# A change to a kernel

A Trainium2 kernel in raw Bass. Each change is traced through the code before it is run; then its result is given, and at the end why.

## The inputs

From the reference program:

~~~python
D_MODEL = 2048
BATCH = 1
SEQ = 512
DEPTH = 1
DEC_BATCH = 8
DEC_SEQ = 8
PAST_LEN = 2048
PAGE_SIZE = 128
A_WINDOWS = (128, 512, 2048)
A_DILATIONS = (1, 4, 16)
A_GROUPS = 3
A_HEADS = 8
A_HEAD_DIM = 128
A_WIDTH = A_HEADS * A_HEAD_DIM
A_QBLOCK = 128
ATT_SCALE = A_HEAD_DIM ** -0.5
SSM_D_INNER = D_MODEL
SSM_HEAD_DIM = 64
SSM_HEADS = SSM_D_INNER // SSM_HEAD_DIM
SSM_GROUPS = 8
SSM_D_STATE = 128
SSM_CONV_W = 4
SSM_CHUNK = 128
SSM_CONV_DIM = SSM_D_INNER + 2 * SSM_GROUPS * SSM_D_STATE
QKV_WIDTH = A_GROUPS * A_WIDTH
IN_SPLITS = (QKV_WIDTH, QKV_WIDTH, QKV_WIDTH, A_WIDTH, SSM_D_INNER, SSM_CONV_DIM, SSM_HEADS, D_MODEL, D_MODEL)
IN_WIDTH = sum(IN_SPLITS)
NORM_EPS = 1e-6
kernel_name = "hybrid_dilated_attn_ssd_step"
_drawn_inputs = setup_inputs
def setup_inputs(seed: int = 0) -> dict:
    key = jax.random.key(seed)
    ks = jax.random.split(key, 24)
    f32 = jnp.float32
    def nrm(k, shape, s):
        return jax.random.normal(k, shape, f32) * s
    wb = [min(w, PAST_LEN) for w in A_WINDOWS]
    kv_shape = lambda n: (DEPTH, DEC_BATCH, n, 2, A_HEADS, A_HEAD_DIM)
    dt0 = jnp.exp(jax.random.uniform(ks[15], (DEPTH, SSM_HEADS), f32, np.log(1e-3), np.log(1e-1)))
    return {
        "x_prompt": nrm(ks[0], (BATCH, SEQ, D_MODEL), 1.0),
        "x_sample": nrm(ks[1], (DEC_BATCH, DEC_SEQ, D_MODEL), 1.0),
        "cache_a_w128": nrm(ks[2], kv_shape(wb[0]), 1.0),
        "cache_a_w512": nrm(ks[3], kv_shape(wb[1]), 1.0),
        "cache_a_w2048": nrm(ks[4], kv_shape(wb[2]), 1.0),
        "state_conv": nrm(ks[5], (DEPTH, DEC_BATCH, SSM_CONV_W - 1, SSM_CONV_DIM), 1.0),
        "state_ssm": nrm(ks[6], (DEPTH, DEC_BATCH, SSM_HEADS, SSM_HEAD_DIM, SSM_D_STATE), 0.1),
        "c_prompt": nrm(ks[7], (BATCH, D_MODEL), 1.0),
        "c_sample": nrm(ks[8], (DEC_BATCH, D_MODEL), 1.0),
        "w_ada": nrm(ks[9], (DEPTH, D_MODEL, 3 * D_MODEL), 0.2 * D_MODEL ** -0.5),
        "b_ada": nrm(ks[10], (DEPTH, 3 * D_MODEL), 0.01),
        "g_pre": 1.0 + nrm(ks[11], (DEPTH, D_MODEL), 0.05),
        "g_post": 1.0 + nrm(ks[12], (DEPTH, D_MODEL), 0.05),
        "w_in": nrm(ks[13], (DEPTH, D_MODEL, IN_WIDTH), D_MODEL ** -0.5),
        "conv_w": nrm(ks[14], (DEPTH, SSM_CONV_W, SSM_CONV_DIM), SSM_CONV_W ** -0.5),
        "conv_b": nrm(ks[16], (DEPTH, SSM_CONV_DIM), 0.01),
        "dt_bias": dt0 + jnp.log(-jnp.expm1(-dt0)),
        "a_log": jnp.log(jax.random.uniform(ks[17], (DEPTH, SSM_HEADS), f32, 1.0, 16.0)),
        "d_skip": 1.0 + nrm(ks[18], (DEPTH, SSM_HEADS), 0.05),
        "g_ssm": 1.0 + nrm(ks[19], (DEPTH, SSM_D_INNER), 0.05),
        "w_o_a": nrm(ks[20], (DEPTH, A_WIDTH, D_MODEL), A_WIDTH ** -0.5),
        "w_o_b": nrm(ks[21], (DEPTH, SSM_D_INNER, D_MODEL), SSM_D_INNER ** -0.5),
        "w_o": nrm(ks[22], (DEPTH, D_MODEL, D_MODEL), D_MODEL ** -0.5),
    }
def setup_inputs(seed=0):
    import zlib
    import numpy as np
    out = dict(_drawn_inputs(seed))
    spreads = {}
    factors = {'g_post': 8.0, 'conv_b': 3.402, 'd_skip': 8.0, 'g_ssm': 8.0, 'w_o_a': 4.46}
    for name, (base, spread) in spreads.items():
        noise = np.random.default_rng([zlib.crc32(name.encode()), seed]).standard_normal(out[name].shape)
        drawn = base * np.exp(spread * noise) if base else spread * noise
        out[name] = __import__('jax').numpy.asarray(drawn.astype(out[name].dtype))
    for name, factor in factors.items():
        out[name] = (out[name] * factor).astype(out[name].dtype)
    return out
~~~

## The kernel

This version passes the check below. Parts that the changes do not touch are left out, as marked.

~~~python
from contextlib import ExitStack
import concourse.bass as bass
from concourse import mybir
F32 = mybir.dt.float32
F32R = mybir.dt.float32r
ACT = mybir.ActivationFunctionType
ALU = mybir.AluOpType
AX = mybir.AxisListType.X
ds = bass.ds
P = 128
D = 2048
KT = D // P
SEQ = 512
NB = 8
NT = 8
SAMP = NB * NT
TOK = SEQ + SAMP
NSEQ = 1 + NB
GROUPS = ((128, 1), (512, 4), (2048, 16))
H = 8
E = 128
AW = H * E
# ... lines 23 to 28 left out
SH = 32
# ... lines 30 to 33 left out
HALF = TOK // 2
# ... lines 35 to 40 left out
def shape_constants():
# ... lines 42 to 59 left out
    causal = (i[:, None] <= i[None, :]).astype(np.float32)
# ... lines 61 to 67 left out
class Mem:
    def __init__(self, nc, ctx):
        self.nc, self.ctx = nc, ctx
        self.sems = []
# ... lines 72 to 75 left out
    def sem(self, name):
# ... lines 77 to 79 left out
        self.sems.append(self.nc.alloc_semaphore(name=name))
# ... lines 81 to 88 left out
UNITS = ([("q", g, h) for g in (2, 1, 0) for h in range(H)]
# ... lines 90 to 97 left out
A0, B0, O0 = NU1, NU1 + KT, NU1 + 2 * KT
UNITS += [(kind, 0, n) for kind in "ABO" for n in range(KT)]
NU = len(UNITS)
KINDS = [kind for kind, _, _ in UNITS]
# ... lines 102 to 104 left out
KA = AW // P
# ... lines 106 to 111 left out
SLOT_OF = {entry: NADA + i if i else NADA - 2 for i, entry in enumerate(STREAM)}
ENTRY = {s: entry for entry, s in SLOT_OF.items()}
ENTRY.update({s: ("a", n) for n, s in enumerate(ADA_SLOT)})
SLOT, BEFORE, LOADS = [], [], []
# ... lines 116 to 174 left out
SPLIT_OA, SPLIT_Y, SPLIT_M = KT, KT + KA, 2 * KT + KA
# ... lines 176 to 184 left out
def phase_all(nc, A, S):
    with ExitStack() as ctx:
        m = Mem(nc, ctx)
        ident, vec = m.sb("ident_sb", [P, P]), m.sb("vec", [P, 240])
# ... lines 189 to 192 left out
        ev = m.sb("ev", [P, 2, TOK])
        fold = m.sb("fold", [P, SAMP])
        small = m.sb("small", [P, 40])
        causal, ones = m.sb("causal_sb", [P, P]), m.sb("ones_m", [P, P])
        side = m.sb("side", [P, 18432])
        acc = [m.ps(f"acc{i}", (P, 2, 512)) for i in range(2)]
        ps_t, ps_w, ps_s = m.ps("ps_t"), m.ps("ps_w"), m.ps("ps_s", (P, 1024))
# ... lines 200 to 297 left out
        def hT_loads(g, k):
            return sum(1 for gg in range(g + 1) for kk in range(4) if (gg, kk) <= (g, k) and hT_buf(gg, kk) == hT_buf(g, k))
        def h0T(g, k):
            i = hT_buf(g, k)
            return (xa_free if g == SG - 1 else spare)[:, 512 + 512 * i:1024 + 512 * i] if i else side[:, 7936:8448]
        X, Y, Z = (ps_t, ps_w), ps_s[:, 0:512], ps_s[:, 512:1024]
        outs = [side[:, D * t:D * (t + 1)] for t in range(5)]
        gpost, gateP, gateS = (side[:, D * i:D * (i + 1)] for i in (5, 6, 7))
        xT = ([raw[:, i, :, :].rearrange("p k n -> p (k n)") for i in range(3)]
# ... lines 307 to 314 stand in the diff
        w_in, ra_in = sems("w_in0", "w_in1", "w_in2"), sems("ra_in0", "ra_in1", "ra_in2")
        c_act, c_t, v_t, set_up, pool_set = sems("c_act", "c_t", "v_t", "set_up", "pool_set")
        part_c, part_t = sems("part_c", "part_t")
        ada_used, sq_done, root_done, rstd_done, x_scaled = sems("ada_used", "sq_done", "root_done", "rstd_done", "x_scaled")
        mod_done, h_t, h_m, h_f, a_in, a_hi, a_lo = *sems("mod_done", "h_t", "h_m", "h_f"), sems("a_in0", "a_in1", "a_in2", "a_in3"), *sems("a_hi", "a_lo")
        gate_d, gate_out = sems("gate_d", "gate_out")
        hi, lo, used, evac = sems("hi_done", "lo_done", "mm_done", "evac_done")
        stored = sems("stored0", "stored1")
        tok_t, tok_c, tok_out = sems("tok_t", "tok_c", "tok_out")
        smp_t, smp_c, smp_out = sems("smp_t", "smp_c", "smp_out")
        q_in, d_in, n_in, nq_in = sems("q_in0", "q_in1"), sems("d_in0", "d_in1"), *sems("n_in", "nq_in")
        d_mul, d_sum, n_mul, n_sum = sems("d_mul", "d_sum", "n_mul", "n_sum")
        sm_m, sm_x, sm_e, sm_w = sems("sm_m", "sm_x", "sm_e", "sm_w")
        o_add, fold_t, zd_in, os_g, os_out = sems("o_add", "fold_t", "zd_in", "os_g", "os_out")
        qk_in, va_in, za_in, oa_out = sems("qk_in", "va_in", "za_in", "oa_out")
        at_sc, at_m, at_x, at_e, at_i, at_pt, at_pc, at_o, at_on, at_ot, at_g = sems(
            "at_sc", "at_m", "at_x", "at_e", "at_i", "at_pt", "at_pc", "at_o", "at_on", "at_ot", "at_g")
        copied = m.sem("copied")
        dt_d, dt_a, dt_t, dt_c, cs_out = sems("dt_d", "dt_a", "dt_t", "dt_c", "cs_out")
        st_in, ev_s, cv, xa_s = sems("st_in", "ev_s", "cv", "xa_s")
        sel_t, sel_c, conv_out, tt, xd, bt = sems("sel_t", "sel_c", "conv_out", "tt", "xd", "bt")
        csr_in, dd, d4, de, el, e4 = sems("csr_in0", "csr_in1"), *sems("dd", "d4", "de", "el", "e4")
        cb_t, cb_m, md, cs, xe, yt, stt, yd, sd = sems("cb_t", "cb_m", "md", "cs", "xe", "yt", "stt", "yd", "sd")
        hT_in, h0_in = sems("hT_in0", "hT_in1", "hT_in2"), sems("h0_in0", "h0_in1")
        bm, sn_m, sn_t, sn_a, s_out = sems("bm", "sn_m", "sn_t", "sn_a", "s_out")
# ... lines 340 to 346 stand in the diff
        outp = [A["p_kv128"][0, 0], A["p_kv512"][0, 0], A["p_kv2048"][0, 0]]
        STEPS = 4 * H * 5
        def step_of(half):
            j = half - ATT0
            return (j // 20, j % 20 // 5, j % 5) if 0 <= j < STEPS else None
        def back_of(half):
            j = half - ATT0
            return ((j - 5) // 20, (j - 5) % 20 // 5) if 5 <= j <= STEPS + 4 and j % 5 == 1 else None
# ... lines 355 to 360 stand in the diff
            elif KINDS[u] == "B":
                eng.wait_ge(mr_d, 2 * (u - B0) + 1)
            else:
                eng.wait_ge(evac, EVACS[u])
        @block.sync
        def _(sp):
            def slot_free(s):
# ... lines 368 to 371 left out
                if kind == "u":
                    sp.wait_ge(lo, n + 1)
                    if KINDS[n] == "A":
                        sp.wait_ge(ma_d, n - A0 + 1)
# ... lines 376 to 395 left out
            sp.dma_start(crow[0:1, :], A["c_prompt"]).then_inc(c_in, 16)
            sp.dma_start(crow[1:NSEQ, :], A["c_sample"]).then_inc(c_in, 16)
            sp.dma_start(ident[:, :], A["ident"]).then_inc(c_in, 16)
            r = 0
            for name in ("b_ada", "g_pre", "g_ssm", "conv_b"):
                src = A[name].rearrange("a (r p) -> (a r) p", p=P)
                sp.dma_start(vrows[r:r + src.shape[0], :], src).then_inc(v_in, 16)
                r += src.shape[0]
# ... lines 404 to 411 left out
            sp.dma_start(causal[:, :], A["causal"]).then_inc(const_in, 16)
# ... lines 413 to 589 left out
            def out_loads(half):
# ... lines 591 to 596 left out
                if half == 2 * A0 - 3:
                    sp.wait_ge(used, A0)
# ... lines 599 to 601 left out
                for k in range(KA):
                    if half == 2 * A0 + 2 + 2 * k:
# ... lines 604 to 611 left out
                for n in range(KT):
                    if half == 2 * (B0 + n) - 1:
                        sp.wait_ge(used, B0)
                        sp.wait_ge(stored[(A0 + n) % 2], 16 * STORES[(A0 + n) % 2][A0 + n])
# ... lines 616 to 619 left out
                if half == 2 * O0 + 1:
                    sp.wait_ge(a_lo, SPLIT_M + KT)
                    sp.wait_ge(gate_out, 16)
                    sp.dma_start(gpost, A["g_post"][0:1, :].to_broadcast((P, D))).then_inc(fin_in, 16)
                    sp.dma_start(gateP, S["gate"][0:1, :].to_broadcast((P, D))).then_inc(fin_in, 16)
                    for b in range(NB):
                        sp.dma_start(gateS[b * NT:(b + 1) * NT, :], S["gate"][b + 1:b + 2, :].to_broadcast((NT, D))).then_inc(fin_in, 16)
            def seen(u):
                lag = 8 if u < BLOCK0 else 6 if u < A0 + 2 else 2 if u < A0 + 4 else 4
                return max(0, 2 * min(u, NGATE + 2) - 4, 2 * u - lag)
            for u in range(NU + 4):
                if 0 < u < NU:
# ... lines 632 to 639 left out
                for half in range(seen(u), seen(u + 1)):
# ... lines 641 to 643 left out
                    decode_loads(half)
                    attention_loads(half)
                    dt_loads(half)
                    for g in range(SG):
                        if half == 2 * UNIT["x", g, 0]:
                            state_rows(g)
# ... lines 650 to 666 stand in the diff
            sp.wait_ge(p_out, SG * 32)
        @block.gpsimd
        def _(pool):
            nc.gpsimd.memset(eps, EPS).then_inc(pool_set, 1)
            nc.gpsimd.memset(ones[:, :], 1.0).then_inc(pool_set, 1)
            pieces = [(gi, row, n, b) for b in range(NB) for gi, row, n in
                      [(2, 204 * i, 204) for i in range(10)] + [(1, 168 * i, 168) for i in range(3)] + [(0, 0, 120)]]
            def copy(gi, row, n, b):
                src = cache[gi][b:b + 1, NT + row:NT + row + n, :, :, :].rearrange("b s k h e -> (b s k h e)")
                dst = newbuf[gi][b:b + 1, row:row + n, :, :, :].rearrange("b s k h e -> (b s k h e)")
                pool.dma_start(dst.rearrange("(q x) -> q x", q=16), src.rearrange("(q x) -> q x", q=16)).then_inc(copied, 16)
            def ssm(g, o):
                if o == 4:
# ... lines 680 to 683 left out
                    nc.gpsimd.tensor_tensor(Bm, Bt[0:SAMP, 0, :].unsqueeze(1).broadcast_to((SAMP, NB, P)),
                                            owner.unsqueeze(2).broadcast_to((SAMP, NB, P)), ALU.mult).then_inc(bm, 1)
                    pool.wait_ge(bm, g + 1)
                if o in (6, 12):
# ... lines 688 to 690 left out
                    for hh in range(2):
                        rows = slice(64 * hh, 64 * hh + 64)
                        nc.gpsimd.tensor_tensor(h0(g, j)[rows, :, :], h0(g, j)[rows, :, :],
                                                ElS[rows, 2 * j + hh, NT - 1:SAMP:NT].unsqueeze(2).broadcast_to((64, NB, P)),
                                                ALU.mult).then_inc(sn_m, 1)
                    pool.wait_ge(sn_m, 4 * g + 2 * j + 2)
            def weights_low(u):
                cols = unit_cols(u)[1]
# ... lines 699 to 702 left out
                nc.gpsimd.tensor_tensor(wl[:, u % 2, 0:kt, 0:cols], raw[:, SLOT[s], 0:kt, 0:cols],
                                        wh[:, u % 2, 0:kt, 0:cols].bitcast(F32), ALU.subtract).then_inc(lo, 1)
            sent = 0
            weights_low(0)
            for u in range(NU):
                if u + 1 < NU:
                    weights_low(u + 1)
                if 1 <= u < 11 or 85 <= u < A0 or B0 <= u:
                    if sent < len(pieces):
                        copy(*pieces[sent])
                        sent += 1
                for half in (2 * u, 2 * u + 1):
                    for g, o in ssm_steps(half):
                        if o in (4, 6, 12):
# ... lines 717 to 722 stand in the diff
            for t in range(4):
                act_e.dma_start(x[:, t, :], A["x_prompt"][0, t * P:(t + 1) * P, :]).then_inc(x_in, 16)
            act_e.dma_start(x[0:SAMP, 4, :], A["x_sample"].rearrange("b t d -> (b t) d")).then_inc(x_in, 16)
            act_e.wait_ge(c_in, 48)
            nc.scalar.activation(cact, crow, ACT.Silu).then_inc(c_act, 1)
            act_e.wait_ge(x_in, 80)
            act_e.wait_ge(c_t, 1)
            for t in range(5):
                n = P if t < 4 else SAMP
                if t:
                    act_e.wait_ge(sq_done, t)
                nc.scalar.activation(sq[0:n, :], x[0:n, t, :], ACT.Square, accum_out=ssq[0:n, t:t + 1]).then_inc(sq_done, 1)
            act_e.wait_ge(sq_done, 5)
# ... lines 736 to 742 stand in the diff
                s, cols, kt = SLOT_OF["u", u], unit_cols(u)[1], depth(u)
                act_e.wait_ge(w_in[SLOT[s]], 16 * (LOADS[s]))
                if u >= 2:
                    act_e.wait_ge(used, u - 1)
                nc.scalar.activation(wh[:, u % 2, 0:kt, 0:cols], raw[:, SLOT[s], 0:kt, 0:cols], ACT.Copy).then_inc(hi, 1)
            def store_rows(u):
# ... lines 749 to 753 left out
                nc.scalar.activation(tokst[:, 0:4, :], ps_t[:, :].rearrange("p (t e) -> p t e", e=E), ACT.Copy).then_inc(tok_c, 1)
# ... lines 755 to 757 left out
                if kind == "v":
                    cols = slice(gi * AW + h * E, gi * AW + (h + 1) * E)
                    act_e.dma_start(S["kvtok"][:, cols].rearrange("(t p) e -> p t e", p=P), tokst[:, 0:4, :]).then_inc(tok_out, 16)
            def store_samples(u):
# ... lines 762 to 766 left out
                nc.scalar.activation(tokst[0:SAMP, 4, :], ps_t[0:SAMP, 0:E], ACT.Copy).then_inc(smp_c, 1)
# ... lines 768 to 772 left out
            def ev_free(u):
# ... lines 774 to 784 left out
                elif kind == "O":
                    act_e.wait_ge(o_t, n + 1)
            def store_unit(u):
                c, (col, cols) = u % 2, unit_cols(u)
                kind, g, n = UNITS[u]
                act_e.wait_ge(used, u + 1)
                banks = acc[c][0:cols, :, 0:HALF]
# ... lines 792 to 830 left out
            def softmax(half):
                if half == VALS0 - 1:
                    for t in range(NT):
# ... lines 834 to 836 left out
                        nc.scalar.activation(sc[:, t, :, :], sc[:, t, :, :], ACT.Exp, bias=dst8[:, 0, t:t + 1], scale=SCALE,
                                             accum_out=dst8[:, 2, t:t + 1]).then_inc(sm_e, 1)
                if half == NEWS0 + 7:
                    act_e.wait_ge(sm_x, 3)
                    nc.scalar.activation(fin[:, 9, :], fin[:, 9, :], ACT.Exp, scale=SCALE).then_inc(sm_e, 1)
                    for t in range(NT):
                        act_e.wait_ge(sm_e, NT + 1 + t)
                        nc.scalar.activation(snf[:, t, :], snf[:, t, :], ACT.Exp, bias=fin[:, 3, t:t + 1], scale=SCALE,
                                             accum_out=fin[:, 2, t:t + 1]).then_inc(sm_e, 1)
# ... lines 846 to 853 left out
            def ssm(g, o):
# ... lines 855 to 864 left out
                for i in {2: (0,), 3: (1, 2), 4: (3, 4)}.get(o, ()):
# ... lines 866 to 869 left out
                    nc.scalar.activation(Bt[0:n, i, :], X[i % 2][0:n, 2 * P:3 * P], ACT.Copy).then_inc(bt, 1)
# ... lines 871 to 887 left out
                if o == 17:
                    act_e.wait_ge(st_t, g + 1)
                    nc.scalar.activation(Sout, Y[:, 0:2 * P].rearrange("p (j n) -> p j n", j=2), ACT.Copy).then_inc(st_c, 1)
# ... lines 891 to 893 left out
                    nc.scalar.activation(ysq, yT, ACT.Square).then_inc(ysq_d, 1)
                if o == 18:
                    act_e.wait_ge(ss_t, g + 1)
                    for half, bank in enumerate((Y, Z)):
                        nc.scalar.activation(rst[:, half * HALF:(half + 1) * HALF], bank[:, 0:HALF], ACT.Sqrt,
                                             bias=eps, scale=1.0 / (2 * P)).then_inc(rt, 1)
                if o == 20:
                    act_e.wait_ge(yr, 2 * g + 2)
                    for j in range(2):
                        nc.scalar.activation(ysq[:, j, :], yT[:, j, :], ACT.Copy, scale=vec[:, 64 + 2 * g + j:65 + 2 * g + j]).then_inc(yn, 1)
            def split_oa():
                act_e.wait_ge(used, A0)
                for k in range(KA):
                    act_e.wait_ge(a_in[k % 4], 16 * (k // 4 + 1))
                    src = xa2[:, 0, k, :] if k < 4 else oL[:, k, :].bitcast(F32)
                    nc.scalar.activation(oH[:, k, :], src, ACT.Copy).then_inc(a_hi, 1)
            def split_y(k):
                act_e.wait_ge(a_in[k % 4], 16 * (k // 4 + 3))
                if k >= KA:
                    act_e.wait_ge(used, B0)
                nc.scalar.activation(y_high(k), y_raw(k), ACT.Copy).then_inc(a_hi, 1)
            def split_m(n):
# ... lines 916 to 930 stand in the diff
                if u + 1 < NU:
                    high(u + 1)
                if u and u - 1 in HEAD_ROWS:
                    store_rows(u - 1)
                if KINDS[u - 1] == "A":
                    store_a(u - 1 - A0)
                if u == O0:
# ... lines 938 to 944 left out
                for k in range(KA):
                    if u == A0 + 2 + k:
                        split_y(k)
                if u == B0:
# ... lines 949 to 951 left out
                    store_unit(u)
                if u and u - 1 in LAST_ROWS:
                    store_samples(u - 1)
                attention(2 * u + 1)
                softmax(2 * u + 1)
# ... lines 957 to 968 stand in the diff
        def _(pe):
            ps_h = [a[:, :, :].rearrange("p a n -> p (a n)") for a in acc]
            pe.wait_ge(c_act, 1)
            for k in range(KT):
                mm = nc.tensor.transpose(ps_t[:, k * NSEQ:(k + 1) * NSEQ], cact[:, k * P:(k + 1) * P], ident[0:NSEQ, 0:NSEQ])
            mm.then_inc(c_t, 1)
            pe.wait_ge(set_up, 2)
            def vectors():
                pe.wait_ge(v_in, 80)
                nc.tensor.transpose(ps_w[:, 0:112], vrows, ident[0:112, 0:112])
                nc.tensor.transpose(ps_w[:, 128:256], cwrows, ident[:, :]).then_inc(v_t, 1)
            def partial_sums(src, n):
                for k in range(KT):
                    q = 32 * (k % 4)
                    mm = nc.tensor.matmul(ps_s[q:q + 32, (n % 2) * 512:(n % 2) * 512 + P], c32[:, k, :], raw[:, SLOT[src], k, :],
                                          start=(k < 4), stop=(k >= KT - 4))
                mm.then_inc(ada_used, 1)
# ... lines 986 to 991 left out
            def feature_sums(n):
# ... lines 993 to 997 left out
                nc.tensor.matmul((ps_t, ps_w)[n % 2][:, 0:NSEQ], part[:, n % 2, :], pick, start=True, stop=True).then_inc(part_t, 1)
            def columns(k):
                if k >= 2:
                    pe.wait_ge(h_f, k - 1)
                for t in range(5):
                    n = P if t < 4 else SAMP
                    mm = nc.tensor.transpose(ps_h[k % 2][:, t * P:t * P + n], x[0:n, t, k * P:(k + 1) * P], ident[0:n, 0:n])
                mm.then_inc(h_t, 1)
# ... lines 1006 to 1024 left out
            def gate_rows(n):
# ... lines 1026 to 1028 left out
                nc.tensor.matmul(ps_w[0:NSEQ, 0:P], pick, part[:, n % 2, :], start=True, stop=True).then_inc(part_t, 1)
            def multiply(u, half):
                c, cols, kt, kind = u % 2, unit_cols(u)[1], depth(u), KINDS[u]
                if half == 0:
                    pe.wait_ge(lo, u + 1)
                    if u >= 2:
# ... lines 1035 to 1043 stand in the diff
                    nc.tensor.matmul(out, wh[:, c, k, 0:cols], low, start=False, stop=False)
                    mm = nc.tensor.matmul(out, wl[:, c, k, 0:cols], high, start=False, stop=(k == kt - 1))
                if half == 1:
                    mm.then_inc(used, 1)
            def token_rows(u):
                n = HEAD_ROWS.index(u)
                pe.wait_ge(evac, EVACS[u])
                pe.wait_ge(smp_c, sum(1 for v in LAST_ROWS if v < u))
                for t in range(4):
                    mm = nc.tensor.transpose(ps_t[:, t * P:(t + 1) * P], ev[:, u % 2, t * P:(t + 1) * P], ident[:, :])
                mm.then_inc(tok_t, 1)
            def sample_rows(u):
# ... lines 1056 to 1060 left out
                nc.tensor.transpose(ps_t[0:SAMP, 0:P], ev[:, u % 2, SEQ:TOK], ident[:, :]).then_inc(smp_t, 1)
            def attention(half):
                if back := back_of(half):
                    n = 4 * back[0] + back[1]
                    pe.wait_ge(at_on, n + 1)
                    nc.tensor.transpose(ps_w[:, 2 * P:3 * P], oN, ident[:, :]).then_inc(at_ot, 1)
                if at := step_of(half):
                    h, r, step = at
                    n = 4 * h + r
                    if step == 0:
# ... lines 1071 to 1074 left out
                        nc.tensor.matmul(ps_s[:, 0:512], qk[:, 0, r:SEQ:4], qk[:, 3, :], start=True, stop=True)
                        nc.tensor.matmul(ps_s[:, 512:640], qk[:, 1, r:SEQ:4], qk[:, 4, r:SEQ:4], start=True, stop=True)
                        nc.tensor.matmul(ps_s[:, 640:768], qk[:, 2, r:SEQ:4], qk[:, 5, r:SEQ:4], start=True,
                                         stop=True).then_inc(at_sc, 1)
                    if step == 2:
                        pe.wait_ge(at_e, n + 1)
                        for y in range(6):
                            mm = nc.tensor.transpose(ps_s[:, y * P:(y + 1) * P], prow[:, y * P:(y + 1) * P], ident[:, :])
                        mm.then_inc(at_pt, 1)
                    if step == 4:
# ... lines 1085 to 1089 left out
                        for y in range(6):
                            vt = y if y < 4 else (4 + r if y == 4 else 8 + r)
                            mm = nc.tensor.matmul(ps_w[:, P:2 * P], pT[:, y, :], vP[:, vt, :], start=(y == 0), stop=(y == 5))
                        mm.then_inc(at_o, 1)
            def fold_halves():
                pe.wait_ge(o_add, 5)
                for t in range(NT):
                    mm = nc.tensor.matmul(ps_t[:, t * SAMP:(t + 1) * SAMP], og[:, 0, t, :], fold[:, :], start=True, stop=True)
                mm.then_inc(fold_t, 1)
            def dt_columns():
                pe.wait_ge(dt_d, 5)
                pe.wait_ge(at_pc, 4 * H)
                for c, t0, n in SORDER:
                    mm = nc.tensor.transpose(Y[0:n, c * SH:(c + 1) * SH], dtv[:, t0:t0 + n], ident[0:SH, 0:SH])
                for c, t0, n in SORDER:
                    mm = nc.tensor.transpose(Z[0:n, c * SH:(c + 1) * SH], csv[:, t0:t0 + n], ident[0:SH, 0:SH])
                mm.then_inc(dt_t, 1)
            def columns_of(g, i):
# ... lines 1108 to 1115 left out
                for q in range(3):
                    mm = nc.tensor.transpose(X[i % 2][0:n, q * P:(q + 1) * P], xa[:, q, t0:t0 + n], ident[:, :])
# ... lines 1118 to 1127 left out
            def outputs(g, i):
# ... lines 1129 to 1142 left out
                for h in range(4):
                    out = Y[64 * (h % 2):64 * (h % 2) + 64, (h // 2) * P:(h // 2) * P + n]
                    mm = nc.tensor.matmul(out, xdt[0:n, i, h, :], dec[0:n, h, 0:n], start=True, stop=(i < 2))
                    if i >= 2:
                        mm = nc.tensor.matmul(out, St[:, h * 64:(h + 1) * 64], Cs[:, h, :], start=False, stop=True)
                if i < 4:
                    j = i // 2
                    pe.wait_ge(hT_in[hT_buf(g, i)], 16 * hT_loads(g, i))
                    for b4 in range(4):
                        b = 4 * (i % 2) + b4
                        mm = nc.tensor.matmul(Y[:, 2 * P + j * SAMP + b * NT:2 * P + j * SAMP + (b + 1) * NT], h0T(g, i)[:, b4 * P:(b4 + 1) * P],
# ... lines 1154 to 1174 left out
            def ssm(g, o):
                if o == 2:
# ... lines 1177 to 1181 left out
                    for q in range(4):
                        mm = nc.tensor.transpose(X[1][0:27, q * P:(q + 1) * P], sel[:, q, :], ident[:, :])
                    mm.then_inc(sel_t, 1)
                    pe.wait_ge(xa_s, g + 1)
                for i in {2: (0,), 3: (1, 2), 4: (3, 4)}.get(o, ()):
# ... lines 1187 to 1193 left out
                if o == 17:
                    pe.wait_ge(yd, 10 * g + 10)
                    pe.wait_ge(sd, 7 * g + 7)
                    for j in range(2):
                        mm = nc.tensor.transpose(Y[:, j * P:(j + 1) * P], St[:, j * P:(j + 1) * P], ident[:, :])
                    mm.then_inc(st_t, 1)
                if o == 18:
# ... lines 1201 to 1204 left out
                    for half, bank in enumerate((Y, Z)):
                        for j in range(2):
                            mm = nc.tensor.matmul(bank[:, 0:HALF], ones[:, :], ysq[:, j, half * HALF:(half + 1) * HALF],
                                                  start=(j == 0), stop=(j == 1))
                    mm.then_inc(ss_t, 1)
            def back(v):
                u = O0 + v
# ... lines 1212 to 1226 stand in the diff
                    token_rows(u - 1)
                attention(2 * u)
                if 2 <= u <= NGATE + 1:
                    gate_rows(u - 2)
                for g, o in ssm_steps(2 * u):
# ... lines 1232 to 1245 left out
                if u > O0:
                    back(u - 1 - O0)
            back(KT - 1)
        @block.vector
        def _(dve):
            TT, TS, TR = nc.vector.tensor_tensor, nc.vector.tensor_scalar, nc.vector.tensor_reduce
            STT, TC = nc.vector.scalar_tensor_tensor, nc.vector.tensor_copy
# ... lines 1253 to 1255 left out
            nc.vector.tensor_copy(c32[:, :, 0:NSEQ], ps_t[:, 0:KT * NSEQ].rearrange("p (k s) -> p k s", s=NSEQ)).then_inc(set_up, 1)
            TT(pick, ident[:, 0:NSEQ], ident[:, 32:32 + NSEQ], ALU.add).then_inc(set_up, 1)
            for q in (2, 3):
                dve.wait_ge(set_up, q + 1)
                TT(pick, pick, ident[:, 32 * q:32 * q + NSEQ], ALU.add).then_inc(set_up, 1)
            TT(fold[:, :], ident[:, 0:SAMP], ident[:, SAMP:P], ALU.add).then_inc(set_up, 1)
            dve.wait_ge(v_t, 1)
            TC(vec[:, 0:112], ps_w[:, 0:112]).then_inc(set_up, 1)
            TC(vec[:, 112:240], ps_w[:, 128:256]).then_inc(set_up, 1)
            dve.wait_ge(set_up, 8)
            TS(b1, vec[:, KT:2 * KT], 1.0, None, ALU.add).then_inc(set_up, 1)
            dve.wait_ge(set_up, 9)
            def partials(n):
# ... lines 1269 to 1271 left out
                nc.vector.tensor_copy(part[:, n % 2, :], ps_s[:, (n % 2) * 512:(n % 2) * 512 + P]).then_inc(part_c, 1)
            def modulate(n):
                k = n // 2
                dve.wait_ge(part_t, n + 1)
                src = (ps_t, ps_w)[n % 2][:, 0:NSEQ]
# ... lines 1277 to 1493 left out
            def conv(g, q):
# ... lines 1495 to 1498 left out
                es, smp = extS[:, q % 2], ev[:, c, SEQ:TOK].rearrange("p (b t) -> p b t", t=NT)
# ... lines 1500 to 1536 left out
            def weighted(g, i):
# ... lines 1538 to 1551 left out
                if i:
                    after(dve, stt, 4 * g + i - 1)
                    dst = xde
                else:
                    after(dve, sn_t, 4 * g)
                    dst = xds
# ... lines 1558 to 1583 left out
            def ssm(g, o):
# ... lines 1585 to 1608 left out
                if o == 15:
                    dve.wait_ge(yz, 6 * g + 4)
                    dve.wait_ge(yd, 10 * g + 2)
                    TT(yT[:, :, SEQ:TOK], yT[:, :, SEQ:TOK], yo, ALU.add).then_inc(yz, 1)
# ... lines 1613 to 1617 left out
                if o == 19:
# ... lines 1619 to 1621 left out
                    TT(yT, yT, rst.unsqueeze(1).broadcast_to((P, 2, TOK)), ALU.mult).then_inc(yr, 1)
            def gate_a(n):
                u = A0 + n
# ... lines 1625 to 1627 left out
                dve.wait_ge(ra_in[SLOT[s]], 16 * sum(1 for v in range(A0, u + 1) if SLOT[SLOT_OF["u", v]] == SLOT[s]))
                if n >= 2:
                    dve.wait_ge(stored[c], 16 * STORES[c][u - 2])
                TT(ev[:, c, :].rearrange("p (a n) -> p a n", a=2), acc[c][:, :, 0:HALF],
                   ra.rearrange("p (a n) -> p a n", a=2), ALU.mult).then_inc(ma_d, 1)
            def gate_b(n):
                u = B0 + n
# ... lines 1635 to 1637 left out
                if n < 2:
                    dve.wait_ge(stored[c], 16 * STORES[c][A0 + KT - 2 + n])
                else:
                    dve.wait_ge(mr_d, 2 * n - 2)
                TT(ev[:, c, :].rearrange("p (a n) -> p a n", a=2), acc[c][:, :, 0:HALF],
                   rbs[:, n % KA, :].rearrange("p (a n) -> p a n", a=2), ALU.mult).then_inc(mr_d, 1)
                dve.wait_ge(mr_d, 2 * n + 1)
                TT(mix[:, n, :], mix[:, n, :], ev[:, c, :], ALU.add).then_inc(mr_d, 1)
            def low_m(n):
                dve.wait_ge(a_hi, SPLIT_M + n + 1)
                TT(hL[:, n, :], mix[:, n, :], hH[:, n, :].bitcast(F32), ALU.subtract).then_inc(a_lo, 1)
            def low_oa(k):
                dve.wait_ge(a_hi, SPLIT_OA + k + 1)
                src = xa2[:, 0, k, :] if k < 4 else oL[:, k, :].bitcast(F32)
                TT(oL[:, k, :], src, oH[:, k, :].bitcast(F32), ALU.subtract).then_inc(a_lo, 1)
            def low_y(k):
                dve.wait_ge(a_hi, SPLIT_Y + k + 1)
                TT(y_low(k), y_raw(k), y_high(k).bitcast(F32), ALU.subtract).then_inc(a_lo, 1)
            outP = side[:, 0:4 * D].rearrange("p (t d) -> p t d", t=4)
            def copy_out(v):
# ... lines 1658 to 1665 stand in the diff
            for half in range(2 * NU):
                u = half // 2
                if half % 2 == 0 and u:
                    if KINDS[u - 1] == "A":
                        gate_a(u - 1 - A0)
                    if KINDS[u - 1] == "B":
                        gate_b(u - 1 - B0)
                if u == A0 and half % 2 == 0:
# ... lines 1674 to 1679 left out
                for n in grains.get(half - KEYS0, ()):
                    key_grain(n)
                softmax(half)
                for n in grains.get(half - VALS0, ()):
# ... lines 1684 to 1694 left out
                if half % 2:
                    for k in range(KA):
                        if u == A0 + 2 + k:
                            low_y(k)
                if half == 2 * B0:
                    for k in range(KA, KT):
                        low_y(k)
                if half == 2 * O0:
                    for n in range(KT):
                        low_m(n)
                if half == 2 * O0 + 2:
                    dve.wait_ge(a_lo, SPLIT_M + KT)
# ... lines 1707 to 1734 stand in the diff
         "d_skip", "g_ssm")
OUTS = (("y_prompt", (1, SEQ, D)), ("y_sample", (NB, NT, D)),
        ("p_kv128", (1, 1, 128, 2, H, E)), ("p_kv512", (1, 1, 512, 2, H, E)), ("p_kv2048", (1, 1, 512, 2, H, E)),
        ("p_conv", (1, 1, CW - 1, CONV)), ("p_ssm", (1, 1, SH, 64, 128)),
        ("s_kv128", (1, NB, 128, 2, H, E)), ("s_kv512", (1, NB, 512, 2, H, E)), ("s_kv2048", (1, NB, 2048, 2, H, E)),
        ("s_conv", (1, NB, CW - 1, CONV)), ("s_ssm", (1, NB, SH, 64, 128)))
def build(nc, A):
    S = {"gate": nc.dram_tensor("gate", (NSEQ, D), F32).ap(),
         "projT": nc.dram_tensor("projT", (INW, TOK), F32).ap(),
         "csT": nc.dram_tensor("csT", (SH, TOK), F32).ap(),
         "ynT": nc.dram_tensor("ynT", (D, TOK), F32).ap(),
         "maT": nc.dram_tensor("maT", (D, TOK), F32).ap(),
         "oaT": nc.dram_tensor("oaT", (AW, TOK), F32).ap(),
# ... lines 1748 to 1776 left out
def kernel(**inputs):
# ... lines 1778 to 1781 left out
    arrays, A = {}, {}
# ... lines 1783 to 1788 left out
    for name, a in arrays.items():
        A[name[3:]] = nc.dram_tensor(name, a.shape, mybir.dt.from_np(a.dtype), kind="ExternalInput").ap()
    for name, shape in OUTS:
        A[name] = nc.dram_tensor(f"out_{name}", shape, F32, kind="ExternalOutput").ap()
# ... lines 1793 to 1795 left out
~~~

## The check

Each version is built for the chip and then run in the instruction-level simulator with its race detector on. The run must end, and the outputs must be finite and agree with the reference within bounds. A version can fail by a data race, a semaphore race, a deadlock, NaN or inf, wrong values, a read of memory that it has not written, or a refusal by the build. The simulator fills memory that was never written with NaN and refuses most reads of bytes that still belong to an earlier tile.

## Change 1, to the kernel above

~~~diff
--- before.py
+++ after.py
@@ -307,8 +307,8 @@
               + [side[:, 16384:18432], gpost])
         osq = fold
         fstat = small[:, 0:15].rearrange("p (t a) -> p t a", a=3)
-        fsum = small[:, 16:36].rearrange("p (t a) -> p t a", a=4)
-        junk = side[:, 16384:16896]
+        fsum = vec[:, 0:5 * KT].rearrange("p (t a) -> p t a", a=KT)
+        junk = causal
         def sems(*names):
             return [m.sem(n) for n in names]
         c_in, v_in, x_in, const_in = sems("c_in", "v_in", "x_in", "const_in")
@@ -340,7 +340,7 @@
         st_t, st_c, p_out = sems("st_t", "st_c", "p_out")
         yz, ysq_d, ss_t, rt, yr, yn, y_out = sems("yz", "ysq_d", "ss_t", "rt", "yr", "yn", "y_out")
         ma_d, mr_in, mr_d = m.sem("ma_d"), sems("mr_in0", "mr_in1"), m.sem("mr_d")
-        o_t, o_c, fin_in, gg_d, f_sum, f_s, f_d, f_out = sems("o_t", "o_c", "fin_in", "gg_d", "f_sum", "f_s", "f_d", "f_out")
+        o_t, o_c, fin_in, gg_d, f_sum, f_s, f_p, f_d, f_out = sems("o_t", "o_c", "fin_in", "gg_d", "f_sum", "f_s", "f_p", "f_d", "f_out")
         block = ctx.enter_context(nc.Block())
         cache = [A["cache_a_w128"][0], A["cache_a_w512"][0], A["cache_a_w2048"][0]]
         newbuf = [A["s_kv128"][0], A["s_kv512"][0], A["s_kv2048"][0]]
@@ -355,6 +355,10 @@
         def after(eng, sem, n):
             if n > 0:
                 eng.wait_ge(sem, n)
+        def out_bank(v, t):
+            if v % 2 == 0:
+                return ps_s[0:P if t < 4 else SAMP, t * P:(t + 1) * P]
+            return ps_t[:, t * P:(t + 1) * P] if t < 4 else ps_w[0:SAMP, 0:P]
         def free_bank(eng, u):
             if KINDS[u] == "A":
                 eng.wait_ge(ma_d, u - A0 + 1)
@@ -650,17 +654,19 @@
                     for g, o in ssm_steps(half):
                         ssm_loads(g, o)
                     out_loads(half)
+            sp.wait_ge(gg_d, 2)
+            sp.dma_start(xT[3], A["x_prompt"][0, 3 * P:4 * P, :]).then_inc(c_in, 16)
+            sp.dma_start(xT[4][0:SAMP, :], A["x_sample"].rearrange("b t d -> (b t) d")).then_inc(c_in, 16)
             sp.wait_ge(lo, NU)
             for t in range(3):
                 sp.dma_start(xT[t], A["x_prompt"][0, t * P:(t + 1) * P, :]).then_inc(x_in, 16)
-            sp.wait_ge(gg_d, 2)
-            sp.wait_ge(sq_done, 25)
-            sp.dma_start(xT[3], A["x_prompt"][0, 3 * P:4 * P, :]).then_inc(c_in, 16)
-            sp.dma_start(xT[4][0:SAMP, :], A["x_sample"].rearrange("b t d -> (b t) d")).then_inc(c_in, 16)
-            for t in range(5):
-                sp.wait_ge(f_d, t + 1)
-                dst = A["y_prompt"][0, t * P:(t + 1) * P, :] if t < 4 else A["y_sample"].rearrange("b t d -> (b t) d")
-                sp.dma_start(dst, outs[t][0:P if t < 4 else SAMP, :]).then_inc(f_out, 16)
+            for t in (0, 1, 2, 4, 3):
+                if t < 4:
+                    sp.wait_ge(f_d, t + 1)
+                    sp.dma_start(A["y_prompt"][0, t * P:(t + 1) * P, :], outs[t]).then_inc(f_out, 16)
+                else:
+                    sp.wait_ge(f_p, 1)
+                    sp.dma_start(A["y_sample"].rearrange("b t d -> (b t) d"), outs[4][0:SAMP, :]).then_inc(f_out, 16)
             sp.wait_ge(f_out, 5 * 16)
             sp.wait_ge(conv_out, SG * 6 * 16)
             sp.wait_ge(s_out, SG * 32)
@@ -717,6 +723,9 @@
                             pool.wait_ge(lo, min(u + 2, NU))
                         ssm(g, o)
             assert sent == len(pieces)
+            pool.wait_ge(f_s, 1)
+            pool.wait_ge(c_in, 80)
+            nc.gpsimd.tensor_tensor(outs[4][0:SAMP, :], outs[4][0:SAMP, :], xT[4][0:SAMP, :], ALU.add).then_inc(f_p, 1)
             pool.wait_ge(copied, 16 * len(pieces))
         @block.scalar
         def _(act_e):
@@ -736,7 +745,7 @@
             act_e.wait_ge(pool_set, 1)
             nc.scalar.activation(root[:, 0:4], ssq[:, 0:4], ACT.Sqrt, bias=eps, scale=1.0 / D).then_inc(root_done, 1)
             nc.scalar.activation(root[0:SAMP, 4:5], ssq[0:SAMP, 4:5], ACT.Sqrt, bias=eps[0:SAMP, :], scale=1.0 / D).then_inc(root_done, 1)
-            for k in range(KT):
+            def split_h(k):
                 act_e.wait_ge(h_f, k + 1)
                 nc.scalar.activation(hH[:, k, :], hF[:, k % 2, :], ACT.Copy).then_inc(a_hi, 1)
             def high(u):
@@ -916,15 +925,19 @@
                 act_e.wait_ge(used, O0)
                 act_e.wait_ge(mr_d, 2 * n + 2)
                 nc.scalar.activation(hH[:, n, :], mix[:, n, :], ACT.Copy).then_inc(a_hi, 1)
-            def squares(q):
-                act_e.wait_ge(o_c, 8 * q + 8)
+            def squares(v):
+                act_e.wait_ge(o_t, v + 1)
+                if v == 0:
+                    act_e.wait_ge(f_sum, 1)
                 for t in range(5):
                     n = P if t < 4 else SAMP
-                    if 5 * q + t:
-                        act_e.wait_ge(sq_done, 5 + 5 * q + t)
-                    nc.scalar.activation(junk[0:n, :], outs[t][0:n, q * 4 * P:(q + 1) * 4 * P], ACT.Square,
-                                         accum_out=fsum[0:n, t, q:q + 1]).then_inc(sq_done, 1)
+                    if 5 * v + t:
+                        act_e.wait_ge(sq_done, 5 + 5 * v + t)
+                    nc.scalar.activation(junk[0:n, :], out_bank(v, t), ACT.Square, accum_out=fsum[0:n, t, v:v + 1]).then_inc(sq_done, 1)
+            for k in range(KT - 1):
+                split_h(k)
             high(0)
+            split_h(KT - 1)
             for u in range(NU):
                 if u == A0:
                     split_oa()
@@ -957,12 +970,15 @@
                 dt_part(2 * u + 1)
                 for g, o in ssm_steps(2 * u + 1):
                     ssm(g, o)
-                v = u - O0
-                if v >= 5 and v % 4 == 1:
-                    squares(v // 4 - 1)
-            squares(3)
+                if u >= O0 + 2:
+                    squares(u - O0 - 2)
+            squares(KT - 2)
+            squares(KT - 1)
             act_e.wait_ge(f_sum, 2)
             nc.scalar.activation(fstat[:, :, 1], fstat[:, :, 0], ACT.Sqrt, bias=eps, scale=1.0 / D).then_inc(root_done, 1)
+            act_e.wait_ge(rstd_done, 3)
+            act_e.wait_ge(o_c, 2 * KT)
+            nc.scalar.activation(outs[4][0:SAMP, :], outs[4][0:SAMP, :], ACT.Copy, scale=fstat[0:SAMP, 4, 2:3]).then_inc(f_s, 1)
             act_e.wait_ge(tok_out, HEAD_OUT[NU - 1])
             act_e.wait_ge(smp_out, LAST_OUT[NU - 1])
         @block.tensor
@@ -1035,9 +1051,9 @@
                         free_bank(pe, u - 2)
                 out = acc[c][0:cols, half, 0:HALF]
                 sl = slice(half * HALF, (half + 1) * HALF)
-                first = {A0: SPLIT_OA, B0: SPLIT_Y, O0: SPLIT_M}.get(u) if half == 0 else None
+                first = {0: 0, A0: SPLIT_OA, B0: SPLIT_Y, O0: SPLIT_M}.get(u) if half == 0 else None
                 for k in range(kt):
-                    if first:
+                    if first is not None:
                         pe.wait_ge(a_lo, first + k + 1)
                     high, low = operand(u, k, sl)
                     nc.tensor.matmul(out, wh[:, c, k, 0:cols], high, start=(k == 0), stop=False)
@@ -1212,15 +1228,11 @@
                 pe.wait_ge(evac, EVACS[u])
                 if v >= 2:
                     pe.wait_ge(o_c, 2 * (v - 1))
+                    pe.wait_ge(sq_done, 5 + 5 * (v - 1))
                 for t in range(5):
                     n = P if t < 4 else SAMP
-                    if v % 2:
-                        dst = ps_t[:, t * P:(t + 1) * P] if t < 4 else ps_w[0:SAMP, 0:P]
-                    else:
-                        dst = ps_s[0:n, t * P:(t + 1) * P]
-                    mm = nc.tensor.transpose(dst, ev[:, u % 2, t * P:t * P + n], ident[:, :])
+                    mm = nc.tensor.transpose(out_bank(v, t), ev[:, u % 2, t * P:t * P + n], ident[:, :])
                 mm.then_inc(o_t, 1)
-            pe.wait_ge(a_lo, KT)
             for u in range(NU):
                 multiply(u, 0)
                 if u and u - 1 in HEAD_ROWS:
@@ -1658,8 +1670,11 @@
                 dve.wait_ge(o_t, v + 1)
                 cols = slice(v * P, (v + 1) * P)
                 src, smp = (ps_t[:, :], ps_w[0:SAMP, 0:P]) if v % 2 else (ps_s[:, 0:512], ps_s[0:SAMP, 512:640])
-                TC(outP[:, :, cols], src.rearrange("p (t c) -> p t c", t=4)).then_inc(o_c, 1)
-                TC(outs[4][0:SAMP, cols], smp).then_inc(o_c, 1)
+                if v == 0:
+                    dve.wait_ge(gg_d, 2)
+                TT(outP[:, :, cols], src.rearrange("p (t c) -> p t c", t=4), gateP[:, cols].unsqueeze(1).broadcast_to((P, 4, P)),
+                   ALU.mult).then_inc(o_c, 1)
+                TT(outs[4][0:SAMP, cols], smp, gateS[0:SAMP, cols], ALU.mult).then_inc(o_c, 1)
             grains = {}
             for n in range(NGR):
                 grains.setdefault(grain_half(n), []).append(n)
@@ -1707,28 +1722,24 @@
                     nc.vector.memset(fsum, 0.0).then_inc(f_sum, 1)
                 if half % 2 == 0 and u - 2 >= O0:
                     copy_out(u - 2 - O0)
-                if half == 2 * NU - 8:
+                if half == 2 * O0 + 3:
                     dve.wait_ge(fin_in, 16 * (2 + NB))
                     TT(gateP, gateP, gpost, ALU.mult).then_inc(gg_d, 1)
                     TT(gateS[0:SAMP, :], gateS[0:SAMP, :], gpost[0:SAMP, :], ALU.mult).then_inc(gg_d, 1)
             copy_out(KT - 2)
             copy_out(KT - 1)
-            dve.wait_ge(sq_done, 25)
+            dve.wait_ge(sq_done, 5 + 5 * KT)
             TR(fstat[:, :, 0], fsum, AX, ALU.add).then_inc(f_sum, 1)
             dve.wait_ge(root_done, 3)
             nc.vector.reciprocal(fstat[:, :, 2], fstat[:, :, 1]).then_inc(rstd_done, 1)
             dve.wait_ge(rstd_done, 3)
-            dve.wait_ge(gg_d, 2)
-            for t in range(5):
-                n = P if t < 4 else SAMP
-                gg = gateP if t < 4 else gateS
-                STT(outs[t][0:n, :], outs[t][0:n, :], fstat[0:n, t, 2:3], gg[0:n, :], ALU.mult, ALU.mult).then_inc(f_s, 1)
-                dve.wait_ge(f_s, t + 1)
+            dve.wait_ge(o_c, 2 * KT)
+            for t in range(4):
                 if t == 0:
                     dve.wait_ge(x_in, 128)
                 if t == 3:
                     dve.wait_ge(c_in, 80)
-                TT(outs[t][0:n, :], outs[t][0:n, :], xT[t][0:n, :], ALU.add).then_inc(f_d, 1)
+                STT(outs[t], outs[t], fstat[:, t, 2:3], xT[t], ALU.mult, ALU.add).then_inc(f_d, 1)
 NORM_ORDER = [[], [], [], [], [], [0, 1], [2, 3], [4, 5], [6, 7], [8], [9], [10], [11], [12], [13], [14]]
 NAMES = ("x_prompt", "x_sample", "cache_a_w128", "cache_a_w512", "cache_a_w2048", "state_ssm",
          "c_prompt", "c_sample", "b_ada", "g_pre", "g_post", "conv_w", "conv_b", "dt_bias", "a_log",
~~~

### Trace

1. The diff, hunk by hunk.
- `fsum` moves from `small` to `vec[:, 0:80]`, viewed as [5, 16]. `junk` moves from `side[:, 16384:16896]` to `causal`.
- Semaphore `f_p` is added.
- `out_bank(v, t)`: even v uses ps_s, odd v uses ps_t and ps_w.
- SP: the xT[3] and xT[4] loads move ahead of `lo, NU`, and the `sq_done, 25` wait goes. Stores run in order 0, 1, 2, 4, 3, and tile 4 waits on `f_p`.
- Pool: one add for the sample tile, behind `f_s` and `c_in`.
- ACT: `split_h` becomes a function, with `high(0)` placed before the last call. `squares(v)` runs per output column block, straight from PSUM. A scaled copy of outs[4] is added.
- PE: unit 0 waits on `a_lo` per k in place of one wait for KT. `back` also waits on `sq_done`.
- DVE: `copy_out` multiplies by the gate, the gate product moves to half 2*O0+3, and the tail becomes one STT for each of four tiles.

2. `fsum` on `vec`. The rows are b_ada 48, g_pre 16, g_ssm 16, conv_b 32, so `vec[:, 0:80]` covers b_ada, g_pre and g_ssm. Is g_ssm still live when the memset runs? It is read as `vec[:, 64 + 2 * g + j...]` in ACT's step o == 20. The memset on DVE stands after `dve.wait_ge(a_lo, SPLIT_M + KT)`. Those increments follow `a_hi` from `split_m`, and ACT's `split_m` waits for `used, O0`. The g_ssm results feed the B units, so their reads are over. conv_b (80:112) and the conv weights (112:240) are untouched. ACT's first write into `fsum` waits for `f_sum, 1`. Partitions 64..127 of tile 4 hold the memset zero when TR reads them.

3. `junk = causal`, [128, 128]; each square writes `junk[0:n, :]` from a 128-column source, so the shapes agree. The mask is for the scan. ACT first writes it at u = O0+2, after `mr_d` and `used, O0` have brought in DVE and PE work from the B units. The exact masking lines are left out. Consecutive writes are chained by `sq_done` 5+5v+t.

4. `sq_done` arithmetic. Five norm squares give 5. Block v brings it to 5+5(v+1). `back(2)` waits for 5+5 = 10, which is `squares(0)`; `back(15)` waits for 75, which is `squares(13)`. DVE's TR waits for 85 = 5+5*16, all blocks.

5. Is there a cycle among PE, ACT and DVE? ACT runs `squares(u - O0 - 2)` at the end of trip u; PE runs `back(u - 1 - O0)` at the end of trip u.
- u = O0+3: `back(2)` needs `squares(0)`, issued at ACT trip O0+2 after `store_unit(O0+2)`. That needs `used` of unit O0+2, already multiplied, and `o_t, 1` from `back(0)` at PE trip O0+1.
- Last: u = NU-1 on ACT runs `squares(13)`. PE's final `back(15)` needs it and no later one. ACT's `squares(14)` and `squares(15)` follow and need o_t 15 and 16.
- `o_c` 2(v-1) covers both increments of `copy_out(v-2)`.
No cycle. PE overwrites a bank only after both readers of block v-2 are finished.

6. Two readers of one bank. `copy_out(v)` on DVE and `squares(v)` on ACT each wait for `o_t, v + 1`. For v = 0 both read `ps_s[:, 0:512]`, and for v = 1 both read ps_t. Does anything order them? The printed lines order neither against the other. The Trainium skill's PSUM page says that a ScalarE read and a VectorE read in the same bank and quadrant collide on hardware, reads against reads included. As a data race there is no writer in the pair: the bytes are constant from `o_t` until `back(v+2)`. The check is a simulator race detector, and whether it counts two reads is not shown. This point stays open as the main risk.

7. Start of the unit loop. `ps_h` aliases acc: `columns(14)` writes acc[0], `columns(15)` acc[1]. The removed `pe.wait_ge(a_lo, KT)` protected those banks. Can unit 0's first matmul, `start=(k == 0)` into acc[0], overwrite what is still read for k = 14? PE first waits for `lo, 1`. Pool's `weights_low(0)` reads wh, which `high(0)` writes, and ACT issues `high(0)` only after `split_h(14)`, which waited for `h_f, 15`. So the k = 14 read of acc[0] is over. The k = 15 read is of acc[1], which unit 1 writes only after unit 0's half 0 has waited for `a_lo, 16`. Pool's wait on `hi` is in a line left out, but is needed by its read of `wh`. `first` = 0 is caught by `is not None`; half 1 follows all 16 waits.

8. Can `high(0)` block the chain? It waits for w_in of unit 0, whose slot is NADA-2, ahead of the last w_ada loads in the stream. DVE's hF[15 % 2] needs the `split_h(13)` read, issued earlier. PE's `columns(15)` needs `h_f, 14`. None needs `split_h(15)`, so no cycle is visible. The memory placement of wh is left out.

9. Gate product at half 2*O0+3. `fin_in` needs 160 = 16*(2+8). SP issues those loads in `out_loads(2*O0+1)`. With seen(u) = 2u-4 that is SP trip u = O0+2. Its slot reuse concerns older units, whose `lo` does not need this DVE step; the load lines themselves are left out. The loads wait for `a_lo, SPLIT_M + KT`, met by DVE at half 2*O0. `copy_out(0)` comes at half 2*O0+4 and waits for `gg_d, 2`, so gateP and gateS are finished.

10. Early xT loads. xT[4] is gpost, read last by the two gate products; `gg_d, 2` covers both. xT[3] is `side[:, 16384:18432]`, beside outs (0:10240) and gpost/gateP/gateS (10240:16384). junk no longer writes there. B-phase operands in `side` are dead, since `gg_d` follows `a_lo, SPLIT_M + KT`. `c_in` is 48 before and 80 after both loads, and both consumers wait for 80, the full count.

11. `copy_out` operands: one PSUM tensor and one SBUF broadcast, [128, 4, 128] each, legal for VectorE, with SBUF output. The squares still measure the ungated values. The result is raw * (gate * gpost) * rstd + x, the old formula reassociated.

12. Tail. ACT scales outs[4] in place after `rstd_done, 3` and `o_c, 32`; `f_s` then lets Pool add xT[4], all in SBUF. SP stores it after `f_p`. DVE's STT runs for t = 0..3 after `o_c, 32`, `x_in, 128` and, at t = 3, `c_in, 80`. SP waits for f_d 1, 2, 3, then f_p, then f_d 4: all are reached. `f_out` is 80 after five stores.

13. Weighing. The riskiest reuse of memory, acc[0] under unit 0, is closed by `high(0)` standing after `split_h(KT - 2)`; PSUM reuse in `back` is closed by `pe.wait_ge(o_c, 2 * (v - 1))` and `pe.wait_ge(sq_done, 5 + 5 * (v - 1))` together. What remains is the unordered pair of reads in step 6, a fault only if the detector counts reads against reads in a bank. Values, counts and waits agree, so a pass is the likelier outcome, with a bank conflict as the alternative.

Verdict before the run: it passes the check (chance of passing: 73 in 100).

### Result

The version failed with a data race.

~~~text
PsumBankConflict: PSUM bank conflict (core 0): Activation READ(ps_s) and the earlier DVE READ(ps_s) both use PSUM bank 6, partitions 0-31, and nothing orders them: the earlier instruction is DVE instruction #1953 and engine Activation is only synchronized with DVE instructions through #1950.
Prior Instruction I-33188 : DVE TensorTensor wait:S[gg_d]>=2 out=[dt.float32@side_set:[[18432, 128], [2048, 4], [1, 128]]] in=[dt.float32@ps_s_set:[[1024, 128], [1, 512]], dt.float32@side_set+12288:[[18432, 128], [0, 4], [1, 128]]] op=AluOpType.mult  update:S[o_c]++1
Current Instruction I-5318 : ACT Activation wait:S[f_sum]>=1 out=[dt.float32@causal_sb_set:[[128, 128], [1, 128]], dt.float32@vec_set:[[240, 128], [1, 1]]] in=[dt.float32@ps_s_set:[[1024, 128], [1, 128]], 0, 1, 0] func=ActivationFunctionType.Square  update:S[sq_done]++1
~~~

## Trying a fix

Step 6 found this. Its unordered pair in `ps_s` is the message's DVE TensorTensor #1953 (`copy_out(0)`) and Activation Square (`squares(0)`) in bank 6, with ACT synchronized only through #1950. Waiting for `o_c` 2v+2 orders every block, including ps_t and ps_w.

~~~diff
--- before.py
+++ after.py
@@ -928,4 +928,5 @@
             def squares(v):
                 act_e.wait_ge(o_t, v + 1)
+                act_e.wait_ge(o_c, 2 * v + 2)
                 if v == 0:
                     act_e.wait_ge(f_sum, 1)
~~~

ACT now reads a block after both DVE reads. `back(v)` already waits for `squares(v - 2)`, so `copy_out(v)` cannot meet that block's squares in the same bank. DVE needs no square before `copy_out(0)`, and later blocks need only older squares, so no cycle shows. Left-out SP waits before `fin_in`, or a hidden race in the early xT[3] load or the tail, remain the risks; a pass is likelier. Chance of passing: 85 in 100.

The patched version passed the check.

The run confirms that ordering ACT's squares behind both DVE reads of the block removes the conflict, and no second fault appeared; the patched version was not run on a chip. It cures the fault and keeps the whole change. It gives up the overlap of the two readers on one block. `act_e.wait_ge(o_t, v + 1)` stays but is now redundant, since `o_c` at 2v+2 implies it. No other printed place needs the same mend.

## Why change 1 failed

The rule that decides the case is the one the Trainium skill's PSUM page gives: two engines may not access one bank and quadrant at the same time, reads against reads included. A common wait for the transposes does not order the two readers.

The kernel before the change had no such pair: its squares read `outs` in SBUF, after `act_e.wait_ge(o_c, 8 * q + 8)`.

A chip would be harmed whenever the reads overlap: the page reports `PSUM_COLLISION`, status 1004, and mostly wrong data for colliding readers, measured for ScalarE reads with VectorE reads.

The trace in hindsight. Step 6 found the pair and cited the rule, then left it open: "whether it counts two reads is not shown". Step 13 turned that into a likely pass, and its clause "a fault only if the detector counts reads against reads in a bank" is false: on a chip the pair is a fault whatever the detector counts. The cited page calls read against read a hardware error, and the missing order was already established, so the step should have ended as the finding. The remark that "the bytes are constant" answers a question about data, not about bank access.

Step 5 holds: `o_c` and `sq_done` protect the banks from PE's overwrite. In the failing version, though, neither orders ACT and DVE on the same block. Step 11 holds for the DVE operand, and does not bear on ACT's read of the same bank. The `gg_d, 2` of step 9 may delay DVE's read, but does not order it with ACT's.

To carry over. When a change moves an ACT or DVE read from SBUF to PSUM, check that it is ordered with every access that another engine makes to the same bank and quadrant, reads included; a shared wait on the PE producer orders neither reader against the other.
